# Layer with gated linear attention, gated recurrence branch and feed-forward network

A Trainium2 kernel in raw Bass, and a series of changes to it. Each change is traced through the code, then its result is given.

The kernel runs one layer over 1024 tokens: a norm, gated linear attention with four heads, a recurrent branch of twelve tiles, their merge, an output projection, a feed-forward part and a final norm. Weights arrive as numbered units in two alternating slots; the activation engine rounds each into `w_hi`, the vector engine puts the remainder in `w_lo`, and the tensor engine sums three partial products into the PSUM tensors `pp[0]` to `pp[3]`. Within a head, eight pairs of chunks pass through `tr_ps`, `at_ps`, `ds_ps` and `o_ps`, which lie in `pp[2]` and `pp[3]`, while the state sits in `s_raw`, `s_hi` and `s_lo`. Each engine runs its own program, and counting semaphores such as `unit_done`, `ps_free`, `s_updated` and `o_ready` order the programs. A wait on an engine's own count orders its successive accesses to one buffer.

## The inputs

The reference program's inputs, by name, type and shape:

~~~text
x: float32 [1, 1024, 1024]
attn_norm: float32 [1, 1024]
w_in: float32 [1, 1024, 7824]
gla_wf2: float32 [1, 16, 512]
gla_bf2: float32 [1, 512]
gla_onorm: float32 [1, 256]
gla_wo: float32 [1, 1024, 1024]
lru_conv_w: float32 [1, 4, 1344]
lru_conv_b: float32 [1, 1344]
lru_wa: float32 [1, 8, 168, 168]
lru_ba: float32 [1, 1344]
lru_wx: float32 [1, 8, 168, 168]
lru_bx: float32 [1, 1344]
lru_a_param: float32 [1, 1344]
lru_wo: float32 [1, 1344, 1024]
w_out: float32 [1, 1024, 1024]
ffn_norm: float32 [1, 1024]
ffn_wup: float32 [1, 1024, 6144]
ffn_conv_w: float32 [1, 3, 6144]
ffn_conv_b: float32 [1, 6144]
ffn_wdown: float32 [1, 3072, 1024]
final_norm: float32 [1024]
~~~

## The kernel

This version passes the check below. Parts that the changes do not touch are left out, as marked.

~~~python
from contextlib import ExitStack
import concourse.bass as bass
from concourse import mybir
F32 = mybir.dt.float32
F32R = mybir.dt.float32r
ALU = mybir.AluOpType
ACT = mybir.ActivationFunctionType
P = 128
D = 1024
S = 1024
KD = D // P
HALF = 512
EPS = 1e-6
HEADS, DK, DV, CHUNK = 4, 128, 256, 64
RANK = 16
PAIRS = S // P
GATE_NORM = 16.0
LW = 1344
BW = LW // 8
LT = 112
LTILES = LW // LT
LGROUPS = LTILES // 3
FF = 3 * D
FT = FF // P
C_Q = 0
C_K = C_Q + HEADS * DK
C_V = C_K + HEADS * DK
C_G = C_V + HEADS * DV
C_F = C_G + HEADS * DV
C_LX = C_F + RANK
C_LG = C_LX + LW
C_GA = C_LG + LW
C_GB = C_GA + D
U_F = 0
U_QKV0 = 1
U_HEAD = U_QKV0 + 4
U_G3 = U_HEAD + 6 * (HEADS - 1)
U_YA = U_G3 + 2
U_LRU = U_YA + 2 * KD
U_GB = U_LRU + 8 * LGROUPS
U_YB = U_GB + KD
U_OUT = U_YB + 2 * KD
U_UP = U_OUT + 2 * KD
U_DN = U_UP + 2 * FT
U_END = U_DN + 2 * FT
A_NORM, A_BF2, A_ONORM, A_FNORM, A_FB, A_W2 = 0, 8, 12, 14, 22, 70
N_A = A_W2 + 2 * FT
N_B = 4 * FT
L_W, L_B, L_BA, L_BX, L_AP = 0, 4 * LTILES, 5 * LTILES, 6 * LTILES, 7 * LTILES
N_L = 8 * LTILES
class Unit:
    def __init__(self, const, per=0, i=None, extra=(0, 0), apart=(0, 0)):
        self.const, self.per, self.i, self.extra, self.apart = const, per, i, extra, apart
    def __add__(self, n):
        return Unit(self.const + n, self.per, self.i, self.extra, self.apart)
    def value(self, const, per):
        return const if self.i is None else self.i * per + const
    def slot(self):
        return self.const % 2
    def done(self, n=1):
        return self.value(self.const + n, self.per)
    def loaded(self):
        return self.value(16 * (self.const // 2 + 1 + 3 * self.extra[0]), 8 * self.per + 48 * self.extra[1])
    def ps(self, n=0):
        return self.value(self.const // 2 + n - self.apart[0], self.per // 2 - self.apart[1])
def lru_unit(g, r):
    return Unit(U_LRU + r, 8, g, extra=(int(r >= 6), 1), apart=(int(r >= 8), 1))
def ffn_unit(j):
    apart = LGROUPS + 2 * KD
    return late_unit(U_UP + 2 * j, apart=apart) if isinstance(j, int) else late_unit(U_UP, 2, j, apart=apart)
def gb_uses(slot):
    return sum(1 for u in range(U_YB) if u % 2 == slot) - LGROUPS
def late_unit(const, per=0, i=None, apart=LGROUPS):
    return Unit(const, per, i, extra=(LGROUPS, 0), apart=(apart, 0))
class Order:
    def __init__(self, eng, sem):
        self.eng, self.sem, self.base, self.n = eng, sem, 0, 0
    def after(self, ins):
        ins.then_inc(self.sem, 1)
        self.n += 1
        self.eng.wait_ge(self.sem, self.base + self.n)
    def enter(self, i, per):
        self.saved = (self.base, self.n, per)
# ... lines 84 to 88 left out
def build(nc, x, attn_norm, w_in, gla_wf2, gla_bf2, gla_onorm, gla_wo, lru_conv_w, lru_conv_b,
# ... lines 90 to 93 left out
    with ctx:
        def sb(name, shape, dt=F32, scope=ctx):
            return scope.enter_context(nc.sbuf_tensor(name, shape, dt))
        def sem(name):
            return ctx.enter_context(nc.semaphore(name))
# ... lines 99 to 171 left out
        lc = sb("lc", [LT, 3, S], scope=lru)
        lru.close()
        mg = ExitStack()
        hl_lo = sb("hl_lo", [LT, LTILES, S], F32R, mg)
        t_b = sb("t_b", [P, KD, S], scope=mg)
        m = sb("m", [P, KD, S], scope=mg)
        mg.close()
        oscope = ExitStack()
        x2 = sb("x2", [P, KD, S], scope=oscope)
        xn2 = sb("xn2", [P, 2, S], scope=oscope)
        xr2 = sb("xr2", [P, 2, S], scope=oscope)
        oscope.close()
        fscope = ExitStack()
        hid = sb("hid", [P, FT, S], scope=fscope)
        ug = sb("ug", [P, S], scope=fscope)
        uv = sb("uv", [P, S], scope=fscope)
        ad_hi = sb("ad_hi", [P, 2, HALF], F32R, fscope)
        ad_lo = sb("ad_lo", [P, 2, HALF], F32R, fscope)
        fscope.close()
        h_scope.close()
        h2 = ExitStack()
        hl_hi = sb("hl_hi", [LT, LTILES, S], F32R, h2)
        yb = sb("yb", [P, S], scope=h2)
        ao_hi = sb("ao_hi", [P, 2, HALF], F32R, h2)
        ao_lo = sb("ao_lo", [P, 2, HALF], F32R, h2)
        h2.close()
        h3 = ExitStack()
        g_hi = sb("g_hi", [P, KD, S], F32R, h3)
        g_lo = sb("g_lo", [P, KD, S], F32R, h3)
        h3.close()
        h4 = ExitStack()
        y = sb("y", [P, KD, S], scope=h4)
        final_gain = sb("final_gain", [P, D], scope=h4)
        junk = sb("junk", [P, S], scope=h4)
        h4.close()
        pp = [ctx.enter_context(nc.psum_tensor(f"pp{i}", [P, 1024], F32)) for i in range(4)]
        at_ps, o_ps = pp[2][:, 0:P], pp[2][:, HALF:HALF + DV]
        tr_ps, ds_ps = pp[3][:, 0:P + DV], pp[3][:, HALF:2 * HALF]
        m_dram = nc.dram_tensor("m_scratch", [P, KD, S], F32, kind="Internal").ap()
        x2_dram = nc.dram_tensor("x2_scratch", [P, KD, S], F32, kind="Internal").ap()
# ... lines 212 to 292 left out
        def gla_q(t, p, c):
            return t[:, p * 256 + c * P:p * 256 + (c + 1) * P]
        def gla_q_tokens(t, p):
            return t[:, p * 256:p * 256 + 384].rearrange("a (c x) -> a c x", x=192)[:, :, 0:CHUNK]
# ... lines 297 to 299 left out
        def chunks(t, c):
            return t[:, :].rearrange("a (p x) -> a p x", x=P)[:, :, c * CHUNK:(c + 1) * CHUNK]
        def f32(ap):
            return ap.bitcast(F32)
        def cols(src, c0, n):
            return src[0].rearrange("(k p) e -> p k e", p=P)[:, :, ds(c0, n)]
# ... lines 306 to 330 left out
            def load_cols(u, w, c0, n=P):
                load(u, cols(w, c0, n), shape=(KD, n))
# ... lines 333 to 387 left out
        def _(pool):
# ... lines 389 to 395 left out
            nc.gpsimd.affine_select(out=causal[:, :], in_=causal[:, :], compare_op=ALU.is_ge, fill=0.0,
                                    base=0, pattern=[[1, P]], channel_multiplier=-1).then_inc(setup, 1)
            pool.wait_ge(setup, 6)
            nc.gpsimd.memset(causal[0:CHUNK, CHUNK:P], 0.0).then_inc(setup, 1)
# ... lines 400 to 403 left out
            with pool.Fori(0, LGROUPS) as g:
                for r in (6, 7):
                    u = lru_unit(g, r)
                    pool.wait_ge(w_split, u.done(-1))
                    pool.sem_inc(gate_slots_freed, 1)
                    nc.gpsimd.memset(w_raw[:, u.slot(), :], 0.0).then_inc(zeroed, 1)
# ... lines 410 to 426 left out
        def _(act):
            order = Order(act, act_order)
            fn = nc.scalar.activation
            def round_unit(u):
                act.wait_ge(w_loaded[u.slot()], u.loaded())
                if u.const >= 2:
                    act.wait_ge(unit_done, u.done(-1))
                fn(w_hi[:, u.slot(), :], w_raw[:, u.slot(), :], ACT.Copy).then_inc(w_rounded, 1)
            def rsqrt_seed(n0, n1, nth):
                act.wait_ge(ms_ready, nth)
                order.after(fn(rs[:, n0:n1], ms[:, n0:n1], ACT.Ln))
                fn(rs[:, n0:n1], rs[:, n0:n1], ACT.Exp, scale=-0.5).then_inc(rs0_ready, 1)
            def round_transposed(dst, xr, t, nth):
                act.wait_ge(xr_ready, nth)
                fn(dst[:, :, t * P:(t + 1) * P], xr[:, t % 2, :].rearrange("p (k c) -> p k c", c=P),
                   ACT.Copy).then_inc(xr_rounded, 1)
# ... lines 443 to 446 left out
            for t in range(KD):
                act.wait_ge(x_loaded[t], 16)
                fn(h_lo[:, t, :], x_in[:, t, :], ACT.Square, accum_out=sumsq[:, t:t + 1]).then_inc(squared, 1)
                if t % 4 == 3:
                    rsqrt_seed(t - 3, t + 1, t // 4 + 1)
            round_unit(Unit(U_F))
            for t in range(KD):
                round_transposed(h_hi, xr1, t, t + 1)
            round_unit(Unit(U_QKV0))
            def gla_gate(u, h, d):
                act.wait_ge(unit_done, (u + d).done())
                fn(sg[:, d, :], pp[(u + d).slot()][:, :], ACT.Tanh, scale=0.5).then_inc(g_tanh, 1)
            def gla_qkv(u, h, final):
                act.wait_ge(z_ready, h + 1)
                fn(g1[:, :], pp[2][:, :], ACT.Abs, bias=vec_a[:, ds(h + A_BF2, 1)]).then_inc(z_abs, 1)
                act.wait_ge(z_abs, h + 1)
                order.after(fn(g1[:, :], g1[:, :], ACT.Exp, scale=-1.0))
                fn(g1[:, :], g1[:, :], ACT.Ln, bias=1.0).then_inc(sp_ready, 1)
                round_unit(u + 1)
                if final:
                    rsqrt_seed(0, PAIRS, h + 2)
                act.wait_ge(cum_ready, h + 1)
                fn(g1[:, :], cum[:, :], ACT.Exp, scale=1.0 / GATE_NORM).then_inc(gates_ready, 1)
                fn(g2[:, :], cum[:, :], ACT.Exp, scale=-1.0 / GATE_NORM).then_inc(gates_ready, 1)
                fn(decay[:, :], cum[:, CHUNK - 1:S:CHUNK], ACT.Exp, scale=1.0 / GATE_NORM)
                act.wait_ge(bdiff_ready, h + 1)
                fn(ks[:, :], ks[:, :], ACT.Exp, scale=1.0 / GATE_NORM).then_inc(gates_ready, 1)
                act.wait_ge(ps_free[u.slot()], u.ps(1))
                fn(q_chunks(q_hi, 0), chunks(g1, 0), ACT.Copy)
                fn(q_chunks(q_hi, 1), chunks(g1, 1), ACT.Copy).then_inc(qk_rounded, 1)
                round_unit(u + 2)
                act.wait_ge(ps_free[(u + 1).slot()], (u + 1).ps(1))
                fn(k_hi[:, :], g2[:, :], ACT.Copy).then_inc(qk_rounded, 1)
                round_unit(u + 3)
                for d in range(2):
                    v = u + (2 + d)
                    act.wait_ge(unit_done, v.done())
                    if d == 0 and final:
                        act.wait_ge(oT_ready, h * 2)
                    fn(vo[:, :, d * P:(d + 1) * P], pp[v.slot()][:, :].rearrange("p (n c) -> p n c", c=P),
                       ACT.Copy).then_inc(ps_free[v.slot()], 1)
                    if d == 0:
                        round_unit(u + 4)
            def gla_steps(u, h):
                for p in range(PAIRS):
                    n = h * PAIRS + p
                    if p % 4 == 0:
                        round_unit(u + (1 + p // 4))
                    act.wait_ge(tr_ready, n + 1)
                    if p:
                        act.wait_ge(o_ready, n)
                    fn(kt_hi[0:CHUNK, 0, :], tr_ps[0:CHUNK, 0:P], ACT.Copy)
                    fn(kt_hi[CHUNK:P, 1, :], tr_ps[CHUNK:P, 0:P], ACT.Copy)
                    fn(v_hi[:, :], tr_ps[:, P:], ACT.Copy).then_inc(kv_rounded, 1)
                    act.wait_ge(at_masked, n + 1)
                    fn(at_hi[:, :], at_raw[:, :], ACT.Copy).then_inc(at_rounded, 1)
                    if p == 5:
                        gla_gate(u, h, 0)
                    act.wait_ge(s_updated, n * 2 + 1)
                    fn(s_hi[:, 1, :], s_raw[:, :], ACT.Copy).then_inc(s_rounded, 1)
                    act.wait_ge(o_ready, n + 1)
                    order.after(fn(vo[:, p, :], o_ps, ACT.Copy))
                    fn(squares[:, :], vo[:, p, :], ACT.Square, accum_out=sumsq[:, p:p + 1]).then_inc(o_stored, 1)
                    act.wait_ge(s_updated, n * 2 + 2)
                    fn(s_hi[:, 0, :], s_raw[:, :], ACT.Copy).then_inc(s_rounded, 1)
                gla_gate(u, h, 1)
            gla_qkv(Unit(U_QKV0), 0, False)
# ... lines 514 to 519 left out
            rsqrt_seed(0, PAIRS, 2 + HEADS)
            act.wait_ge(og_ready, 2 * HEADS)
            for k in range(KD):
                fn(og_hi[:, k, :], og_raw[:, k, :], ACT.Copy).then_inc(og_rounded, 1)
            with act.Fori(0, KD) as c:
                u = Unit(U_YA, 2, c)
                round_unit(u + 1)
                act.wait_ge(unit_done, u.done())
                act.wait_ge(ps_free[(u + 1).slot()], (u + 1).ps())
                fn(t_a[:, :], pp[u.slot()][:, :], ACT.Tanh, scale=0.5).then_inc(ps_free[u.slot()], 1)
                round_unit(u + 2)
            act.wait_ge(m_stored, 16 * KD)
            with act.Fori(0, LGROUPS) as g:
                order.enter(g, 3)
                for r in range(6):
                    round_unit(lru_unit(g, r + 1))
                    if r >= 3:
                        u = lru_unit(g, r)
                        act.wait_ge(unit_done, u.done())
                        fn(hl[:, ds(g * 3 + (r - 3), 1), :].rearrange("p a s -> p (a s)"),
                           pp[u.slot()][0:LT, :], ACT.Gelu_apprx_tanh).then_inc(ps_free[u.slot()], 1)
                round_unit(lru_unit(g, 7))
                act.wait_ge(xc_split, g * 3 + 1)
                for o in range(3):
                    if o == 2:
# ... lines 545 to 559 left out
            with act.Fori(0, KD // 2) as c:
                for r in range(2):
                    u = late_unit(U_GB + r, 2, c)
                    round_unit(u + 1)
                    act.wait_ge(unit_done, u.done())
                    fn(t_b[:, ds(c * 2 + r, 1), :].rearrange("p a s -> p (a s)"), pp[u.slot()][:, :],
                       ACT.Tanh, scale=0.5).then_inc(ps_free[u.slot()], 1)
# ... lines 567 to 576 left out
            def contract(raw, a_hi, nk, u0, scale, ready, nth, last):
                for half in range(2):
                    def step(kk, r, more=True):
                        k = kk * 2 + r
                        u = late_unit(u0 + half * nk + r, 2, kk) if not isinstance(kk, int) else \
                            late_unit(u0 + half * nk + 2 * kk + r)
                        if half == 0:
                            act.wait_ge(ready, k + 1)
                        act.wait_ge(unit_done, u.done(-1))
                        fn(a_hi[:, u.slot(), :], raw[:, ds(k, 1), half * HALF:(half + 1) * HALF].rearrange(
                            "p a s -> p (a s)"), ACT.Copy, scale=scale).then_inc(a_rounded, 1)
                        if more:
                            round_unit(u + 1)
                    end = nk // 2 - (1 if last and half else 0)
                    with act.Fori(0, end) as kk:
                        step(kk, 0)
                        step(kk, 1)
                    if last and half:
                        step(end, 0)
                        step(end, 1, more=False)
            contract(m, ao_hi, KD, U_OUT, 0.5, m_ready, 0, False)
            for t in range(KD):
                act.wait_ge(acc_stored, t + 1)
                act.wait_ge(squared, KD + t)
                fn(yb[:, :], x2[:, t, :], ACT.Square, accum_out=sumsq[:, t:t + 1]).then_inc(squared, 1)
                if t % 4 == 3:
                    rsqrt_seed(t - 3, t + 1, 2 + HEADS + t // 4 + 1)
            for t in range(KD):
                round_transposed(g_hi, xr2, t, KD + t + 1)
            act.wait_ge(x2_saved, 16 * KD)
            def ffn_tile(j):
                u = ffn_unit(j)
                round_unit(u + 1)
                act.wait_ge(unit_done, u.done())
                if not isinstance(j, int):
                    act.wait_ge(hid_ready, j)
                fn(ug[:, :], pp[u.slot()][:, :], ACT.Identity, scale=vec_a[:, ds(j + A_W2, 1)],
                   bias=vec_a[:, ds(j + A_FB, 1)]).then_inc(u_first, 1)
                round_unit(u + 2)
                act.wait_ge(ps_free[u.slot()], u.ps(1))
                fn(ug[:, :], ug[:, :], ACT.Gelu_apprx_tanh).then_inc(u_gelu, 1)
                v = u + 1
                act.wait_ge(unit_done, v.done())
                fn(uv[:, :], pp[v.slot()][:, :], ACT.Identity, scale=vec_a[:, ds(j + (A_W2 + FT), 1)],
                   bias=vec_a[:, ds(j + (A_FB + FT), 1)]).then_inc(u_first, 1)
            ffn_tile(0)
            with act.Fori(1, FT) as j:
                ffn_tile(j)
            contract(hid, ad_hi, FT, U_DN, 1.0, hid_ready, 2 * KD, True)
            for t in range(KD):
                act.wait_ge(acc_stored, KD + t + 1)
                act.wait_ge(squared, 2 * KD + t)
                fn(junk[:, :], y[:, t, :], ACT.Square, accum_out=sumsq[:, t:t + 1]).then_inc(squared, 1)
                if t % 4 == 3:
                    rsqrt_seed(t - 3, t + 1, 4 + HEADS + t // 4 + 1)
        @block.vector
        def _(dve):
            order = Order(dve, dve_order)
            after = order.after
            ts, tt, stt = nc.vector.tensor_scalar, nc.vector.tensor_tensor, nc.vector.scalar_tensor_tensor
            copy = nc.vector.tensor_copy
            def split_unit(u):
                dve.wait_ge(w_rounded, u.done())
                tt(w_lo[:, u.slot(), :], w_raw[:, u.slot(), :], f32(w_hi[:, u.slot(), :]),
                   ALU.subtract).then_inc(w_split, 1)
            def rsqrt(n0, n1, width, sums, nth):
                dve.wait_ge(*sums)
# ... lines 644 to 650 left out
            def norm_transposed(src, xn, xr, gain0, dst_hi, dst_lo, base):
                gain = vec_a[:, gain0:gain0 + KD].unsqueeze(2).broadcast_to([P, KD, P])
                def scale(t):
                    if t >= 2:
                        dve.wait_ge(xT_ready, base + t - 1)
                    ts(xn[:, t % 2, :], src[:, t, :], rs[:, t:t + 1], None, ALU.mult).then_inc(xn_ready, 1)
                scale(0)
                scale(1)
                for t in range(KD):
                    dve.wait_ge(xT_ready, base + t + 1)
                    tt(xr[:, t % 2, :].rearrange("p (k c) -> p k c", c=P),
                       pp[t % 4][:, :].rearrange("p (k c) -> p k c", c=P), gain, ALU.mult).then_inc(xr_ready, 1)
                    if t + 2 < KD:
                        scale(t + 2)
                    dve.wait_ge(xr_ready, base + t + 1)
                    dve.wait_ge(xr_rounded, base + t + 1)
                    tt(dst_lo[:, :, t * P:(t + 1) * P], xr[:, t % 2, :].rearrange("p (k c) -> p k c", c=P),
                       f32(dst_hi[:, :, t * P:(t + 1) * P]), ALU.subtract).then_inc(xT_split, 1)
                dve.wait_ge(xT_split, base + KD)
            dve.wait_ge(vecs_T, 3)
            copy(vec_a[:, :], pp[0][:, 0:N_A]).then_inc(vecs, 1)
            copy(vec_b[:, :], pp[1][:, 0:N_B]).then_inc(vecs, 1)
            copy(vec_l[:, :], pp[2][0:LT, 0:N_L]).then_inc(vecs, 1)
            dve.wait_ge(vecs, 3)
            ts(onorm_half[:, :], vec_a[:, A_ONORM:A_FNORM], 0.5, None, ALU.mult)
            ts(half_b[:, :], vec_l[:, L_BA:L_AP], 0.5, None, ALU.mult)
            e, s, z, poly = (soft[:, n, :] for n in range(4))
            dve.wait_ge(soft_e, 1)
# ... lines 679 to 706 left out
            def gla_qkv(u, h, final):
                bias = vec_a[:, ds(h + A_BF2, 1)]
                dve.wait_ge(z_abs, h + 1)
                ts(cum[:, :], pp[2][:, :], bias, 0.0, ALU.add, ALU.min).then_inc(z_free, 1)
                dve.wait_ge(z_free, h + 1)
                dve.wait_ge(sp_ready, h + 1)
                after(tt(cum[:, :], cum[:, :], g1[:, :], ALU.subtract))
                for n in range(S // CHUNK):
                    part = cum[:, n * CHUNK:(n + 1) * CHUNK]
                    scan = nc.vector.tensor_tensor_scan(part, ones[:, :], part, 0.0, ALU.mult, ALU.add)
                scan.then_inc(cum_ready, 1)
                dve.wait_ge(cum_ready, h + 1)
                by_chunk = cum[:, :].rearrange("p (n c) -> p n c", c=CHUNK)
                tt(ks[:, :].rearrange("p (n c) -> p n c", c=CHUNK),
                   by_chunk[:, :, CHUNK - 1:CHUNK].broadcast_to([P, S // CHUNK, CHUNK]), by_chunk,
                   ALU.subtract).then_inc(bdiff_ready, 1)
                split_unit(u + 1)
                if final:
                    rsqrt(0, PAIRS, DV, (o_stored, h * PAIRS), h + 2)
                    tt(vo[:, :, :], vo[:, :, :], rs[:, :].unsqueeze(2).broadcast_to([P, PAIRS, DV]),
                       ALU.mult).then_inc(on_ready, 1)
                dve.wait_ge(gates_ready, h * 3 + 1)
                dve.wait_ge(unit_done, u.done())
                stt(g1[:, :], pp[u.slot()][:, :], DK ** -0.5, g1[:, :], ALU.mult, ALU.mult).then_inc(ps_free[u.slot()], 1)
                dve.wait_ge(qk_rounded, h * 2 + 1)
                for c in range(2):
                    tt(q_chunks(q_lo, c), chunks(g1, c), f32(q_chunks(q_hi, c)), ALU.subtract)
                split_unit(u + 2)
                k = u + 1
                dve.wait_ge(gates_ready, h * 3 + 3)
                dve.wait_ge(unit_done, k.done())
                tt(g2[:, :], pp[k.slot()][:, :], g2[:, :], ALU.mult)
                tt(ks[:, :], pp[k.slot()][:, :], ks[:, :], ALU.mult).then_inc(ps_free[k.slot()], 1)
                dve.wait_ge(qk_rounded, h * 2 + 2)
                tt(k_lo[:, :], g2[:, :], f32(k_hi[:, :]), ALU.subtract).then_inc(qk_split, 1)
                split_unit(u + 3)
                if final:
                    gla_final(h - 1)
                split_unit(u + 4)
            def gla_final(h):
                for d, ps in ((0, pp[3]), (1, pp[2])):
                    dve.wait_ge(oT_ready, h * 2 + (d + 1))
                    stt(og_raw[:, ds(h * 2 + d, 1), :].rearrange("p a s -> p (a s)"), ps[:, :],
                        onorm_half[:, d:d + 1], sg[:, d, :], ALU.mult, ALU.mult).then_inc(og_ready, 1)
            def gla_gate(u, h, d):
                dve.wait_ge(g_tanh, h * 2 + (d + 1))
                stt(sg[:, d, :], sg[:, d, :], 1.0, pp[(u + d).slot()][:, :], ALU.add,
                    ALU.mult).then_inc(ps_free[(u + d).slot()], 1)
            def gla_steps(u, h, more=True):
                nc.vector.memset(s_raw[:, :], 0.0)
                nc.vector.memset(f32(s_hi[:, 0, :]), 0.0)
                nc.vector.memset(f32(s_lo[:, 0, :]), 0.0).then_inc(s_cleared, 1)
                dve.wait_ge(s_cleared, h + 1)
                for p in range(PAIRS):
                    n = h * PAIRS + p
                    if p % 4 == 0:
                        split_unit(u + (1 + p // 4))
                    if p == 4 and more:
                        forget_weights(h + 1)
                    dve.wait_ge(kv_rounded, n + 1)
                    for c in range(2):
                        rows = slice(c * CHUNK, (c + 1) * CHUNK)
                        tt(kt_lo[rows, c, :], tr_ps[rows, 0:P], f32(kt_hi[rows, c, :]), ALU.subtract)
                    dve.wait_ge(at_ready, n + 1)
                    tt(v_lo[:, :], tr_ps[:, P:], f32(v_hi[:, :]), ALU.subtract).then_inc(kv_split, 1)
                    nc.vector.copy_predicated(at_raw[:, :], causal[:, :].bitcast(mybir.dt.uint32),
                                              at_ps).then_inc(at_masked, 1)
                    dve.wait_ge(at_rounded, n + 1)
                    tt(at_lo[:, :], at_raw[:, :], f32(at_hi[:, :]), ALU.subtract).then_inc(at_split, 1)
                    if p == 5:
                        gla_gate(u, h, 0)
                    dve.wait_ge(ds_ready, n + 1)
                    for c in range(2):
                        slot = 1 - c
                        stt(s_raw[:, :], s_raw[:, :], decay[:, 2 * p + c:2 * p + c + 1],
                            ds_ps[:, c * DV:(c + 1) * DV], ALU.mult, ALU.add).then_inc(s_updated, 1)
                        dve.wait_ge(s_updated, n * 2 + (c + 1))
                        dve.wait_ge(s_rounded, n * 2 + (c + 1))
                        tt(s_lo[:, slot, :], s_raw[:, :], f32(s_hi[:, slot, :]), ALU.subtract).then_inc(s_split, 1)
                gla_gate(u, h, 1)
            nc.vector.memset(at_raw[:, :], 0.0)
# ... lines 788 to 798 left out
            gla_final(HEADS - 1)
            dve.wait_ge(og_ready, 2 * HEADS)
            for k in range(KD):
                dve.wait_ge(og_rounded, k + 1)
                tt(og_lo[:, k, :], og_raw[:, k, :], f32(og_hi[:, k, :]), ALU.subtract).then_inc(og_split, 1)
            with dve.Fori(0, KD) as c:
# ... lines 805 to 808 left out
                dve.wait_ge(ps_free[u.slot()], u.ps(1))
                dve.wait_ge(unit_done, wo.done())
                stt(m_a[:, ds(c, 1), :].rearrange("p a s -> p (a s)"), t_a[:, :], 1.0,
                    pp[wo.slot()][:, :], ALU.add, ALU.mult).then_inc(ps_free[wo.slot()], 1)
            dve.wait_ge(m_stored, 16 * KD)
            with dve.Fori(0, LGROUPS) as g:
                order.enter(g, 3 * 4 + 3 * 8)
                for r in range(7):
                    split_unit(lru_unit(g, r + 1))
                    if r < 3:
                        u = lru_unit(g, r)
                        ps = pp[u.slot()]
                        def col(at):
                            return vec_l[:, ds(g * 3 + (at + r), 1)]
                        dve.wait_ge(unit_done, u.done())
                        if r:
                            dve.wait_ge(xc_split, g * 3 + r)
                        after(ts(conv[:, :], ps[0:LT, :], col(L_W + 3 * LTILES), col(L_B), ALU.mult, ALU.add))
                        after(stt(conv[:, 1:], ps[0:LT, :S - 1], col(L_W + 2 * LTILES), conv[:, 1:], ALU.mult, ALU.add))
                        after(stt(conv[:, 2:], ps[0:LT, :S - 2], col(L_W + LTILES), conv[:, 2:], ALU.mult, ALU.add))
                        stt(conv[:, 3:], ps[0:LT, :S - 3], col(L_W), conv[:, 3:], ALU.mult,
                            ALU.add).then_inc(ps_free[u.slot()], 1)
                        dve.wait_ge(ps_free[u.slot()], u.ps(1))
                        after(copy(xc_hi[:, r, :], conv[:, :]))
                        tt(xc_lo[:, r, :], conv[:, :], f32(xc_hi[:, r, :]), ALU.subtract).then_inc(xc_split, 1)
                for o in range(3):
                    A, B, C = la[:, o, :], lb[:, o, :], lc[:, o, :]
# ... lines 836 to 858 left out
            def branch_b(i, n, u):
                c = i * 2 + n
                dve.wait_ge(unit_done, u.done())
                stt(yb[:, :], t_b[:, ds(c, 1), :].rearrange("p a s -> p (a s)"), 1.0, pp[2 + n][:, :],
                    ALU.add, ALU.mult).then_inc(yb_free[n], 1)
                dve.wait_ge(yb_free[n], i + 1)
                merged = m[:, ds(c, 1), :].rearrange("p a s -> p (a s)")
                tt(merged, merged, yb[:, :], ALU.add).then_inc(m_ready, 1)
                dve.wait_ge(m_ready, c + 1)
# ... lines 868 to 879 left out
            def contract(raw, a_hi, a_lo, nk, u0, scale, nth, last, residual, stored):
                for half in range(2):
                    def split_act(kk, r):
                        k = kk * 2 + r
                        slot = (u0 + r) % 2
                        dve.wait_ge(a_rounded, k + (nth + half * nk + 1))
                        stt(a_lo[:, slot, :], raw[:, ds(k, 1), half * HALF:(half + 1) * HALF].rearrange(
                            "p a s -> p (a s)"), scale, f32(a_hi[:, slot, :]), ALU.mult,
                            ALU.subtract).then_inc(a_split, 1)
                    def unit(kk, r):
                        return late_unit(u0 + half * nk + 2 * kk + r) if isinstance(kk, int) else \
                            late_unit(u0 + half * nk + r, 2, kk)
                    def store(t0):
                        for t in range(4):
                            dve.wait_ge(unit_done, u0 + (t0 // 4 + 1) * nk)
                            tt(residual[:, t0 + t, :], pp[t][:, :], residual[:, t0 + t, :],
                               ALU.add).then_inc(acc_stored, 1)
                    split_act(0, 0)
                    if half:
                        store(0)
                    split_unit(unit(0, 1))
                    split_act(0, 1)
                    split_unit(unit(0, 2))
                    end = nk // 2 - (1 if last and half else 0)
                    with dve.Fori(1, end) as kk:
                        for r in range(2):
                            split_act(kk, r)
                            split_unit(unit(kk, r + 1))
                    if last and half:
                        split_act(end, 0)
                        split_unit(unit(end, 1))
                        split_act(end, 1)
                    if not half:
                        dve.wait_ge(*stored)
                store(4)
                dve.wait_ge(acc_stored, nth // (2 * KD) * KD + KD)
# ... lines 916 to 943 left out
        def _(pe):
            mm = nc.tensor.matmul
            def split_product(dst, s_hi_, s_lo_, m_hi_, m_lo_, start, stop):
                mm(dst, s_hi_, m_hi_, start=start, stop=False)
                mm(dst, s_hi_, m_lo_, start=False, stop=False)
                return mm(dst, s_lo_, m_hi_, start=False, stop=stop)
# ... lines 950 to 955 left out
            def project(u, a_hi, a_lo, n=P, parts=range(8), wait_k=None):
                if 0 in parts:
                    begin(u)
                for part in parts:
                    half, k0 = part // 4, 2 * (part % 4)
                    for k in (k0, k0 + 1):
                        if wait_k and half == 0:
                            pe.wait_ge(wait_k, k + 1)
                        tok = slice(half * HALF, (half + 1) * HALF)
                        last = split_product(pp[u.slot()][0:n, tok], *weights(u, k, n), a_hi[:, k, tok],
                                             a_lo[:, k, tok], k == 0, k == KD - 1)
                if 7 in parts:
                    last.then_inc(unit_done, 1)
            def transpose_tiles(xn, base, free):
                for t in range(KD):
                    pe.wait_ge(xn_ready, base + t + 1)
                    if t >= 4:
                        pe.wait_ge(xr_ready, base + t - 3)
                    elif free:
                        pe.wait_ge(*free)
                    for k in range(KD):
                        last = nc.tensor.transpose(pp[t % 4][:, k * P:(k + 1) * P],
# ... lines 978 to 984 left out
            transpose_tiles(xn1, 0, (vecs, 3))
            pe.wait_ge(xT_split, KD)
            project(Unit(U_F), h_hi, h_lo)
            def gla_qkv(u, h, final):
                pe.wait_ge(wf_ready, h + 1)
                if final:
                    pe.wait_ge(o_stored, h * PAIRS)
                else:
                    pe.wait_ge(ps_free[0], 1)
                for half in range(2):
                    tok = slice(half * HALF, (half + 1) * HALF)
                    last = split_product(pp[2][:, tok], wf_hi[:, :], wf_lo[:, :], f_hi[:, tok], f_lo[:, tok],
                                         True, True)
                last.then_inc(z_ready, 1)
                project(u, h_hi, h_lo)
                project(u + 1, h_hi, h_lo)
                if final:
                    gla_final(h - 1)
                project(u + 2, h_hi, h_lo)
                project(u + 3, h_hi, h_lo)
            def gla_final(h):
                pe.wait_ge(on_ready, h + 1)
                pe.wait_ge(s_updated, (h + 1) * (2 * PAIRS))
                for d, ps in ((0, pp[3]), (1, pp[2])):
                    for p in range(PAIRS):
                        last = nc.tensor.transpose(ps[:, p * P:(p + 1) * P], vo[:, p, d * P:(d + 1) * P], ident[:, :])
                    last.then_inc(oT_ready, 1)
            def gla_steps(u, h):
                pe.wait_ge(qk_split, h + 1)
                for v in (0, 1):
                    w = u + (v - 2)
                    pe.wait_ge(ps_free[w.slot()], w.ps(1))
                pe.wait_ge(z_free, h + 1)
                pe.wait_ge(w_split, u.done())
                for p in range(PAIRS):
                    n = h * PAIRS + p
                    tok = slice(p * P, (p + 1) * P)
                    if p:
                        pe.wait_ge(kv_split, n)
                    nc.tensor.transpose(tr_ps[:, 0:P], ks[:, tok], ident[:, :])
                    nc.tensor.transpose(tr_ps[:, P:2 * P], vo[:, p, 0:P], ident[:, :])
                    nc.tensor.transpose(tr_ps[:, 2 * P:], vo[:, p, P:], ident[:, :]).then_inc(tr_ready, 1)
                    if p:
                        pe.wait_ge(at_masked, n)
                    split_product(at_ps, k_hi[:, tok], k_lo[:, tok], gla_q_tokens(q_hi, p), gla_q_tokens(q_lo, p),
                                  True, True).then_inc(at_ready, 1)
                    g = u + p // 4
                    project(g, h_hi, h_lo, parts=[2 * (p % 4)])
                    pe.wait_ge(kv_split, n + 1)
                    if p:
                        pe.wait_ge(s_updated, n * 2)
                    for c in range(2):
                        last = split_product(ds_ps[:, c * DV:(c + 1) * DV], kt_hi[:, c, :], kt_lo[:, c, :],
                                             v_hi[:, :], v_lo[:, :], True, True)
                    last.then_inc(ds_ready, 1)
                    project(g, h_hi, h_lo, parts=[2 * (p % 4) + 1])
                    if p:
                        pe.wait_ge(o_stored, n)
                    pe.wait_ge(at_split, n + 1)
                    split_product(o_ps, at_hi[:, :], at_lo[:, :], v_hi[:, :], v_lo[:, :], True, False)
                    if p:
                        pe.wait_ge(s_split, n * 2)
                    else:
                        pe.wait_ge(s_cleared, h + 1)
                    split_product(o_ps, gla_q(q_hi, p, 0), gla_q(q_lo, p, 0), s_hi[:, 0, :], s_lo[:, 0, :], False, False)
                    pe.wait_ge(s_split, n * 2 + 1)
                    split_product(o_ps, gla_q(q_hi, p, 1), gla_q(q_lo, p, 1), s_hi[:, 1, :], s_lo[:, 1, :],
                                  False, True).then_inc(o_ready, 1)
            gla_qkv(Unit(U_QKV0), 0, False)
            with pe.Fori(0, HEADS - 1) as h:
                gla_steps(Unit(U_HEAD, 6, h), h)
                gla_qkv(Unit(U_HEAD + 2, 6, h), h + 1, True)
            gla_steps(Unit(U_G3), HEADS - 1)
# ... lines 1058 to 1062 left out
            with pe.Fori(0, LGROUPS) as g:
                for r in range(6):
                    project(lru_unit(g, r), h_hi, h_lo, n=LT)
                wa, wx = lru_unit(g, 6), lru_unit(g, 7)
                pe.wait_ge(w_split, wx.done())
                pe.wait_ge(xc_split, g * 3 + 3)
                for o in range(3):
                    tiles = range(max(0, o - 1), min(2, o + 1) + 1)
                    for u, ps, ready, free in ((wa, pp[2], ra_ready, ra_free), (wx, pp[3], rx_ready, rx_free)):
                        if o:
                            pe.wait_ge(free, g * 3 + o)
                        for half in range(2):
                            tok = slice(half * HALF, (half + 1) * HALF)
                            for k in tiles:
                                c0 = k * 3 * LT + o * LT
                                last = split_product(
                                    ps[0:LT, tok], w_hi[0:LT, u.slot(), c0:c0 + LT], w_lo[0:LT, u.slot(), c0:c0 + LT],
                                    xc_hi[:, k, tok], xc_lo[:, k, tok], k == tiles[0], k == tiles[-1])
                        last.then_inc(ready, 1)
                pe.wait_ge(ra_ready, g * 3 + 3)
                pe.sem_inc(unit_done, 1)
                pe.wait_ge(rx_ready, g * 3 + 3)
                pe.sem_inc(unit_done, 1)
            with pe.Fori(0, KD // 2) as c:
                for r in range(2):
                    project(late_unit(U_GB + r, 2, c), h_hi, h_lo)
            pe.wait_ge(rx_free, LTILES)
            with pe.Fori(0, KD // 2) as c:
                for n in range(2):
                    for r in range(2):
                        u = late_unit(U_YB + 2 * n + r, 4, c)
                        pe.wait_ge(w_split, u.done())
                        for k in range(6):
                            pe.wait_ge(hl_split, 6 * r + k + 1)
                            for half in range(2):
                                tok = slice(half * HALF, (half + 1) * HALF)
                                last = split_product(pp[2 + n][:, tok], *weights(u, k, P, LT), hl_hi[:, 6 * r + k, tok],
                                                     hl_lo[:, 6 * r + k, tok], r + k == 0, r == 1 and k == 5)
                        last.then_inc(unit_done, 1)
            def contract(a_hi, a_lo, nk, u0, nth, free):
                for half in range(2):
                    def step(kk, r, first=False, final=False):
                        u = late_unit(u0 + half * nk + 2 * kk + r) if isinstance(kk, int) else \
                            late_unit(u0 + half * nk + r, 2, kk)
                        pe.wait_ge(w_split, u.done())
                        pe.wait_ge(a_split, kk * 2 + (nth + half * nk + r + 1))
                        for t in range(4):
                            if first and half:
                                pe.wait_ge(acc_stored, nth // (2 * KD) * KD + t + 1)
                            elif first:
                                for wait in free[t]:
                                    pe.wait_ge(*wait)
                            tok = slice(t * P, (t + 1) * P)
                            for c in range(2):
                                col = slice(c * HALF, (c + 1) * HALF)
                                last = split_product(
                                    pp[t][:, col], a_hi[:, u.slot(), tok], a_lo[:, u.slot(), tok],
                                    w_hi[:, u.slot(), col], w_lo[:, u.slot(), col], first, final)
                        last.then_inc(unit_done, 1)
                    step(0, 0, first=True)
                    step(0, 1)
                    with pe.Fori(1, nk // 2 - 1) as kk:
                        step(kk, 0)
                        step(kk, 1)
                    step(nk // 2 - 1, 0)
                    step(nk // 2 - 1, 1, final=True)
            contract(ao_hi, ao_lo, KD, U_OUT, 0,
                     [[(ps_free[0], gb_uses(0))], [(ps_free[1], gb_uses(1))], [(yb_free[0], 4)], [(yb_free[1], 4)]])
            transpose_tiles(xn2, KD, (acc_stored, KD))
            pe.wait_ge(xT_split, 2 * KD)
            with pe.Fori(0, FT) as j:
                for n in range(2):
# ... lines 1135 to 1138 left out
_INS = ["x", "attn_norm", "w_in", "gla_wf2", "gla_bf2", "gla_onorm", "gla_wo", "lru_conv_w", "lru_conv_b",
        "lru_wa", "lru_ba", "lru_wx", "lru_bx", "lru_a_param", "lru_wo", "w_out", "ffn_norm", "ffn_wup",
        "ffn_conv_w", "ffn_conv_b", "ffn_wdown", "final_norm"]
def kernel(**inputs):
# ... lines 1143 to 1148 left out
    for name in _INS:
        a = _np.ascontiguousarray(inputs[name])
        arrays[f"in_{name}_dram"] = a
        args.append(nc.dram_tensor(f"in_{name}_dram", a.shape, _mybir.dt.from_np(a.dtype), kind="ExternalInput").ap())
    out = nc.dram_tensor("out_dram", (1, S, D), _mybir.dt.float32, kind="ExternalOutput").ap()
# ... lines 1154 to 1157 left out
~~~

## The check

Each version is built for the chip and then run in the instruction-level simulator with its race detector on. The run must end, and the outputs must be finite and agree with the reference within bounds. A version can fail by a data race (a PSUM bank conflict among them), a semaphore race, a deadlock, NaN or inf, wrong values, a read of memory that it has not written, or a refusal by the build. The simulator fills memory that was never written with NaN and refuses most reads of bytes that still belong to an earlier tile.

## Change 1, to the kernel above

~~~diff
--- before.py
+++ after.py
@@ -65,9 +65,6 @@
         return self.value(self.const // 2 + n - self.apart[0], self.per // 2 - self.apart[1])
 def lru_unit(g, r):
     return Unit(U_LRU + r, 8, g, extra=(int(r >= 6), 1), apart=(int(r >= 8), 1))
-def ffn_unit(j):
-    apart = LGROUPS + 2 * KD
-    return late_unit(U_UP + 2 * j, apart=apart) if isinstance(j, int) else late_unit(U_UP, 2, j, apart=apart)
 def gb_uses(slot):
     return sum(1 for u in range(U_YB) if u % 2 == slot) - LGROUPS
 def late_unit(const, per=0, i=None, apart=LGROUPS):
@@ -455,6 +452,7 @@
             round_unit(Unit(U_QKV0))
             def gla_gate(u, h, d):
                 act.wait_ge(unit_done, (u + d).done())
+                act.wait_ge(og_ready, h * 2)
                 fn(sg[:, d, :], pp[(u + d).slot()][:, :], ACT.Tanh, scale=0.5).then_inc(g_tanh, 1)
             def gla_qkv(u, h, final):
                 act.wait_ge(z_ready, h + 1)
@@ -493,8 +491,7 @@
                     if p % 4 == 0:
                         round_unit(u + (1 + p // 4))
                     act.wait_ge(tr_ready, n + 1)
-                    if p:
-                        act.wait_ge(o_ready, n)
+                    act.wait_ge(o_ready, n)
                     fn(kt_hi[0:CHUNK, 0, :], tr_ps[0:CHUNK, 0:P], ACT.Copy)
                     fn(kt_hi[CHUNK:P, 1, :], tr_ps[CHUNK:P, 0:P], ACT.Copy)
                     fn(v_hi[:, :], tr_ps[:, P:], ACT.Copy).then_inc(kv_rounded, 1)
@@ -604,12 +601,11 @@
             for t in range(KD):
                 round_transposed(g_hi, xr2, t, KD + t + 1)
             act.wait_ge(x2_saved, 16 * KD)
-            def ffn_tile(j):
-                u = ffn_unit(j)
+            with act.Fori(0, FT) as j:
+                u = late_unit(U_UP, 2, j, apart=LGROUPS + 2 * KD)
                 round_unit(u + 1)
                 act.wait_ge(unit_done, u.done())
-                if not isinstance(j, int):
-                    act.wait_ge(hid_ready, j)
+                act.wait_ge(hid_ready, j)
                 fn(ug[:, :], pp[u.slot()][:, :], ACT.Identity, scale=vec_a[:, ds(j + A_W2, 1)],
                    bias=vec_a[:, ds(j + A_FB, 1)]).then_inc(u_first, 1)
                 round_unit(u + 2)
@@ -619,9 +615,6 @@
                 act.wait_ge(unit_done, v.done())
                 fn(uv[:, :], pp[v.slot()][:, :], ACT.Identity, scale=vec_a[:, ds(j + (A_W2 + FT), 1)],
                    bias=vec_a[:, ds(j + (A_FB + FT), 1)]).then_inc(u_first, 1)
-            ffn_tile(0)
-            with act.Fori(1, FT) as j:
-                ffn_tile(j)
             contract(hid, ad_hi, FT, U_DN, 1.0, hid_ready, 2 * KD, True)
             for t in range(KD):
                 act.wait_ge(acc_stored, KD + t + 1)
@@ -753,6 +746,8 @@
                 stt(sg[:, d, :], sg[:, d, :], 1.0, pp[(u + d).slot()][:, :], ALU.add,
                     ALU.mult).then_inc(ps_free[(u + d).slot()], 1)
             def gla_steps(u, h, more=True):
+                dve.wait_ge(o_ready, h * PAIRS)
+                dve.wait_ge(s_rounded, h * (2 * PAIRS))
                 nc.vector.memset(s_raw[:, :], 0.0)
                 nc.vector.memset(f32(s_hi[:, 0, :]), 0.0)
                 nc.vector.memset(f32(s_lo[:, 0, :]), 0.0).then_inc(s_cleared, 1)
@@ -821,8 +816,7 @@
                         def col(at):
                             return vec_l[:, ds(g * 3 + (at + r), 1)]
                         dve.wait_ge(unit_done, u.done())
-                        if r:
-                            dve.wait_ge(xc_split, g * 3 + r)
+                        dve.wait_ge(xc_split, g * 3 + r)
                         after(ts(conv[:, :], ps[0:LT, :], col(L_W + 3 * LTILES), col(L_B), ALU.mult, ALU.add))
                         after(stt(conv[:, 1:], ps[0:LT, :S - 1], col(L_W + 2 * LTILES), conv[:, 1:], ALU.mult, ALU.add))
                         after(stt(conv[:, 2:], ps[0:LT, :S - 2], col(L_W + LTILES), conv[:, 2:], ALU.mult, ALU.add))
@@ -1024,28 +1018,24 @@
                     nc.tensor.transpose(tr_ps[:, 0:P], ks[:, tok], ident[:, :])
                     nc.tensor.transpose(tr_ps[:, P:2 * P], vo[:, p, 0:P], ident[:, :])
                     nc.tensor.transpose(tr_ps[:, 2 * P:], vo[:, p, P:], ident[:, :]).then_inc(tr_ready, 1)
-                    if p:
-                        pe.wait_ge(at_masked, n)
+                    pe.wait_ge(at_masked, n)
                     split_product(at_ps, k_hi[:, tok], k_lo[:, tok], gla_q_tokens(q_hi, p), gla_q_tokens(q_lo, p),
                                   True, True).then_inc(at_ready, 1)
                     g = u + p // 4
                     project(g, h_hi, h_lo, parts=[2 * (p % 4)])
                     pe.wait_ge(kv_split, n + 1)
-                    if p:
-                        pe.wait_ge(s_updated, n * 2)
+                    pe.wait_ge(s_updated, n * 2)
                     for c in range(2):
                         last = split_product(ds_ps[:, c * DV:(c + 1) * DV], kt_hi[:, c, :], kt_lo[:, c, :],
                                              v_hi[:, :], v_lo[:, :], True, True)
                     last.then_inc(ds_ready, 1)
                     project(g, h_hi, h_lo, parts=[2 * (p % 4) + 1])
-                    if p:
-                        pe.wait_ge(o_stored, n)
+                    if p == 0:
+                        pe.wait_ge(s_cleared, h + 1)
+                    pe.wait_ge(o_stored, n)
                     pe.wait_ge(at_split, n + 1)
                     split_product(o_ps, at_hi[:, :], at_lo[:, :], v_hi[:, :], v_lo[:, :], True, False)
-                    if p:
-                        pe.wait_ge(s_split, n * 2)
-                    else:
-                        pe.wait_ge(s_cleared, h + 1)
+                    pe.wait_ge(s_split, n * 2)
                     split_product(o_ps, gla_q(q_hi, p, 0), gla_q(q_lo, p, 0), s_hi[:, 0, :], s_lo[:, 0, :], False, False)
                     pe.wait_ge(s_split, n * 2 + 1)
                     split_product(o_ps, gla_q(q_hi, p, 1), gla_q(q_lo, p, 1), s_hi[:, 1, :], s_lo[:, 1, :],
@@ -1069,8 +1059,7 @@
                 for o in range(3):
                     tiles = range(max(0, o - 1), min(2, o + 1) + 1)
                     for u, ps, ready, free in ((wa, pp[2], ra_ready, ra_free), (wx, pp[3], rx_ready, rx_free)):
-                        if o:
-                            pe.wait_ge(free, g * 3 + o)
+                        pe.wait_ge(free, g * 3 + o)
                         for half in range(2):
                             tok = slice(half * HALF, (half + 1) * HALF)
                             for k in tiles:
@@ -1089,6 +1078,7 @@
             pe.wait_ge(rx_free, LTILES)
             with pe.Fori(0, KD // 2) as c:
                 for n in range(2):
+                    pe.wait_ge(yb_free[n], c)
                     for r in range(2):
                         u = late_unit(U_YB + 2 * n + r, 4, c)
                         pe.wait_ge(w_split, u.done())
~~~

The change makes many waits that were skipped on a first pass unconditional, adds waits on `og_ready`, `o_ready`, `s_rounded` and `yb_free`, moves the `s_cleared` wait earlier, and folds `ffn_tile(0)` into its loop. Two things are to be checked: whether every newly awaited count is reached without work queued behind that wait, and whether `s_hi` and `s_lo` are cleared only between one head's last use and the next head's first read.

`PAIRS` is 8. Each pair raises `o_ready`, `at_masked` and `o_stored` once and `s_updated`, `s_split` and `s_rounded` twice. At `p` zero the waits ask for 8h or 16h, which is what heads 0 to h-1 leave. `og_ready` at `h * 2` is filled by `gla_final(h - 1)` inside `gla_qkv` for head h, ahead of the steps that wait. `yb_free[n]` at `c` counts earlier trips of `branch_b`, `xc_split` and `free` at `g * 3` count earlier groups, and `hid_ready` at 0 passes. The memsets behind `s_cleared` stand before the vector engine's first `kv_rounded` wait. No count needs work queued behind its wait.

The tensor engine last reads slot 0 of `s_hi` and `s_lo` in head h-1 in the second product into `o_ps` at `p` 7; the third product takes `o_ready` to 8h. The last rounding into slot 0 takes `s_rounded` to 16h. The vector engine awaits both before its memsets. The last memset raises `s_cleared` to h+1, which the tensor engine awaits before any `o_ps` product of head h.

Verdict: it passes the check.

Result: the version passed the check.

## Change 2, on top of change 1

~~~diff
--- before.py
+++ after.py
@@ -452,7 +452,6 @@
             round_unit(Unit(U_QKV0))
             def gla_gate(u, h, d):
                 act.wait_ge(unit_done, (u + d).done())
-                act.wait_ge(og_ready, h * 2)
                 fn(sg[:, d, :], pp[(u + d).slot()][:, :], ACT.Tanh, scale=0.5).then_inc(g_tanh, 1)
             def gla_qkv(u, h, final):
                 act.wait_ge(z_ready, h + 1)
@@ -491,7 +490,8 @@
                     if p % 4 == 0:
                         round_unit(u + (1 + p // 4))
                     act.wait_ge(tr_ready, n + 1)
-                    act.wait_ge(o_ready, n)
+                    if p:
+                        act.wait_ge(o_ready, n)
                     fn(kt_hi[0:CHUNK, 0, :], tr_ps[0:CHUNK, 0:P], ACT.Copy)
                     fn(kt_hi[CHUNK:P, 1, :], tr_ps[CHUNK:P, 0:P], ACT.Copy)
                     fn(v_hi[:, :], tr_ps[:, P:], ACT.Copy).then_inc(kv_rounded, 1)
@@ -1008,13 +1008,12 @@
                 for v in (0, 1):
                     w = u + (v - 2)
                     pe.wait_ge(ps_free[w.slot()], w.ps(1))
+                pe.wait_ge(og_ready, h * 2)
                 pe.wait_ge(z_free, h + 1)
-                pe.wait_ge(w_split, u.done())
                 for p in range(PAIRS):
                     n = h * PAIRS + p
                     tok = slice(p * P, (p + 1) * P)
-                    if p:
-                        pe.wait_ge(kv_split, n)
+                    pe.wait_ge(kv_split, n)
                     nc.tensor.transpose(tr_ps[:, 0:P], ks[:, tok], ident[:, :])
                     nc.tensor.transpose(tr_ps[:, P:2 * P], vo[:, p, 0:P], ident[:, :])
                     nc.tensor.transpose(tr_ps[:, 2 * P:], vo[:, p, P:], ident[:, :]).then_inc(tr_ready, 1)
~~~

The change moves the `og_ready` wait from the activation engine's `gla_gate` to the tensor engine's `gla_steps`, drops the `w_split` wait there, skips `o_ready` at `p` zero and makes `kv_split` unconditional. Two things are to be checked: whether `gla_final` has read `pp[2]` and `pp[3]` before `at_ps` and `tr_ps` are written, and whether `sg` is overwritten only after `gla_final` has read it.

`gla_final(h - 1)` on the vector engine reads `pp[3]`, then `pp[2]`, raising `og_ready` once for each, so 2h means that both reads are over. `tr_ps` lies in `pp[3]` and `at_ps` in `pp[2]`. The tensor engine passes `pe.wait_ge(og_ready, h * 2)` before the pair loop, ahead of the first write to either. The transposes that feed `gla_final` were issued in `gla_qkv`, so the count is reached.

`gla_gate` writes `sg` after `act.wait_ge(unit_done, (u + d).done())`. Unit u receives its part 7 at `p` 3, behind the tensor engine's `og_ready` wait. That `unit_done` value therefore implies `og_ready` at 2h, and the old `sg` has been read.

At `p` zero, `kt_hi` and `v_hi` are written after `tr_ready` reaches 8h+1. The Trainium skill's TensorE page states that matmuls complete in program order, so head h-1's products have read both buffers. `kv_split` stands at 8h by then. The transposes that followed the `w_split` wait read `ks` and `vo`, not weights, and each unit's projection still calls `begin(u)`, on which it relies for its weights.

Verdict: it passes the check.

Result: the version passed the check.

## Change 3, on top of change 2

~~~diff
--- before.py
+++ after.py
@@ -452,6 +452,7 @@
             round_unit(Unit(U_QKV0))
             def gla_gate(u, h, d):
                 act.wait_ge(unit_done, (u + d).done())
+                act.wait_ge(og_ready, h * 2)
                 fn(sg[:, d, :], pp[(u + d).slot()][:, :], ACT.Tanh, scale=0.5).then_inc(g_tanh, 1)
             def gla_qkv(u, h, final):
                 act.wait_ge(z_ready, h + 1)
@@ -490,8 +491,7 @@
                     if p % 4 == 0:
                         round_unit(u + (1 + p // 4))
                     act.wait_ge(tr_ready, n + 1)
-                    if p:
-                        act.wait_ge(o_ready, n)
+                    act.wait_ge(o_ready, n)
                     fn(kt_hi[0:CHUNK, 0, :], tr_ps[0:CHUNK, 0:P], ACT.Copy)
                     fn(kt_hi[CHUNK:P, 1, :], tr_ps[CHUNK:P, 0:P], ACT.Copy)
                     fn(v_hi[:, :], tr_ps[:, P:], ACT.Copy).then_inc(kv_rounded, 1)
@@ -1023,18 +1023,21 @@
                     g = u + p // 4
                     project(g, h_hi, h_lo, parts=[2 * (p % 4)])
                     pe.wait_ge(kv_split, n + 1)
-                    pe.wait_ge(s_updated, n * 2)
+                    if p:
+                        pe.wait_ge(s_updated, n * 2)
                     for c in range(2):
                         last = split_product(ds_ps[:, c * DV:(c + 1) * DV], kt_hi[:, c, :], kt_lo[:, c, :],
                                              v_hi[:, :], v_lo[:, :], True, True)
                     last.then_inc(ds_ready, 1)
                     project(g, h_hi, h_lo, parts=[2 * (p % 4) + 1])
-                    if p == 0:
-                        pe.wait_ge(s_cleared, h + 1)
-                    pe.wait_ge(o_stored, n)
+                    if p:
+                        pe.wait_ge(o_stored, n)
                     pe.wait_ge(at_split, n + 1)
                     split_product(o_ps, at_hi[:, :], at_lo[:, :], v_hi[:, :], v_lo[:, :], True, False)
-                    pe.wait_ge(s_split, n * 2)
+                    if p:
+                        pe.wait_ge(s_split, n * 2)
+                    else:
+                        pe.wait_ge(s_cleared, h + 1)
                     split_product(o_ps, gla_q(q_hi, p, 0), gla_q(q_lo, p, 0), s_hi[:, 0, :], s_lo[:, 0, :], False, False)
                     pe.wait_ge(s_split, n * 2 + 1)
                     split_product(o_ps, gla_q(q_hi, p, 1), gla_q(q_lo, p, 1), s_hi[:, 1, :], s_lo[:, 1, :],
~~~

The change restores `og_ready` and unconditional `o_ready` waits on the activation engine, and on the tensor engine limits `s_updated`, `o_stored` and `s_split` to nonzero `p` and moves `s_cleared` after the first `o_ps` product. Two things are to be checked: whether a head's first writes to `ds_ps` and `o_ps` follow the previous head's last reads, and whether the cleared `s_hi` and `s_lo` are visible before their first read.

`ds_ps` is last read in head h-1 by the `stt` into `s_raw` at `p` 7, which takes `s_updated` to 16h. In the next `gla_qkv` the tensor engine runs `gla_final(h - 1)`, whose wait on `(h + 1) * (2 * PAIRS)` is 16h for that argument. `o_ps` is last read by the copy into `vo`; `order.after` waits for it, and the square behind it takes `o_stored` to 8h. The same `gla_qkv` has, before its first product, `pe.wait_ge(o_stored, h * PAIRS)`, which is 8h. Both waits precede `gla_steps`, so the `s_updated` and `o_stored` waits skipped at `p` zero repeated them. Head 0 has no previous head.

The third memset raises `s_cleared`, and the vector queue is strictly FIFO, so the count h+1 covers all three and head h-1's `s_split` steps queued before them. At `p` zero the first `o_ps` product reads only `at_hi`, `at_lo`, `v_hi` and `v_lo`. The `else` wait stands before the second product, the first to read slot 0. Slot 1 is read only after `s_split` at `n * 2 + 1`. The restored activation waits ask 2h and 8h, both filled before head h's pairs.

Verdict: it passes the check.

Result: the version passed the check.

## Change 4, on top of change 2

~~~diff
--- before.py
+++ after.py
@@ -452,6 +452,7 @@
             round_unit(Unit(U_QKV0))
             def gla_gate(u, h, d):
                 act.wait_ge(unit_done, (u + d).done())
+                act.wait_ge(og_ready, h * 2)
                 fn(sg[:, d, :], pp[(u + d).slot()][:, :], ACT.Tanh, scale=0.5).then_inc(g_tanh, 1)
             def gla_qkv(u, h, final):
                 act.wait_ge(z_ready, h + 1)
@@ -490,8 +491,7 @@
                     if p % 4 == 0:
                         round_unit(u + (1 + p // 4))
                     act.wait_ge(tr_ready, n + 1)
-                    if p:
-                        act.wait_ge(o_ready, n)
+                    act.wait_ge(o_ready, n)
                     fn(kt_hi[0:CHUNK, 0, :], tr_ps[0:CHUNK, 0:P], ACT.Copy)
                     fn(kt_hi[CHUNK:P, 1, :], tr_ps[CHUNK:P, 0:P], ACT.Copy)
                     fn(v_hi[:, :], tr_ps[:, P:], ACT.Copy).then_inc(kv_rounded, 1)
@@ -594,7 +594,6 @@
             contract(m, ao_hi, KD, U_OUT, 0.5, m_ready, 0, False)
             for t in range(KD):
                 act.wait_ge(acc_stored, t + 1)
-                act.wait_ge(squared, KD + t)
                 fn(yb[:, :], x2[:, t, :], ACT.Square, accum_out=sumsq[:, t:t + 1]).then_inc(squared, 1)
                 if t % 4 == 3:
                     rsqrt_seed(t - 3, t + 1, 2 + HEADS + t // 4 + 1)
~~~

The change restores the `og_ready` and unconditional `o_ready` waits on the activation engine and removes the `squared` wait before each `ACT.Square` into `yb`. Two things are to be checked: whether successive writes of `yb` on that engine are ordered by what remains, and whether each `sumsq` column is complete before `rsqrt` reads it.

`fn(yb[:, :], x2[:, t, :], ACT.Square, ...)` writes the whole of `yb` on each of eight trips. Before it remains `act.wait_ge(acc_stored, t + 1)`, a count that the vector engine raises in `store` after `unit_done`, independently of any square. The tensor engine finishes the first step of half 1 of `contract` only after `acc_stored` 1 to 4, and the activation engine's last steps there wait for units of that half, so for `t` 0 to 3 the waits pass at once. `rsqrt_seed` first comes after `t` 3. The square of `t` 1 thus writes `yb` with no wait on the square of `t` 0. The Trainium skill's ScalarE page states that back-to-back ACTIVATEs overlap, so queue order is not completion. These are two unordered writes of `yb`.

Each square fills its own `sumsq` column and still carries `.then_inc(squared, 1)`, and `rsqrt` begins with `dve.wait_ge(*sums)`. That place is unchanged. No printed line reads the squares left in `yb`, so nothing printed shows harm to a chip's outputs; the check's race detector still rejects the version.

Verdict: it fails with a data race.

Result: the version failed with a data race.

~~~text
RaceCondition: Single-core race (core 0)
WRITE(yb) without proper synchronization with prior op WRITE(yb) which is Activation instruction #569, but this WRITE is only synchronized with Activation instructions through #565.
Prior Instruction I-1512 : ACT Activation wait:S[acc_stored]>=1 out=[dt.float32@yb_set:[[1024, 128], [1, 1024]], dt.float32@sumsq_set:[[8, 128], [1, 1]]] in=[dt.float32@x2_set:[[8192, 128], [1, 1024]], 0, 1, 0] func=ActivationFunctionType.Square  update:S[squared]++1
Current Instruction I-1514 : ACT Activation wait:S[acc_stored]>=2 out=[dt.float32@yb_set:[[1024, 128], [1, 1024]], dt.float32@sumsq_set+1:[[8, 128], [1, 1]]] in=[dt.float32@x2_set+1024:[[8192, 128], [1, 1024]], 0, 1, 0] func=ActivationFunctionType.Square  update:S[squared]++1
~~~

## Change 5, on top of change 2

~~~diff
--- before.py
+++ after.py
@@ -452,6 +452,7 @@
             round_unit(Unit(U_QKV0))
             def gla_gate(u, h, d):
                 act.wait_ge(unit_done, (u + d).done())
+                act.wait_ge(og_ready, h * 2)
                 fn(sg[:, d, :], pp[(u + d).slot()][:, :], ACT.Tanh, scale=0.5).then_inc(g_tanh, 1)
             def gla_qkv(u, h, final):
                 act.wait_ge(z_ready, h + 1)
@@ -490,8 +491,7 @@
                     if p % 4 == 0:
                         round_unit(u + (1 + p // 4))
                     act.wait_ge(tr_ready, n + 1)
-                    if p:
-                        act.wait_ge(o_ready, n)
+                    act.wait_ge(o_ready, n)
                     fn(kt_hi[0:CHUNK, 0, :], tr_ps[0:CHUNK, 0:P], ACT.Copy)
                     fn(kt_hi[CHUNK:P, 1, :], tr_ps[CHUNK:P, 0:P], ACT.Copy)
                     fn(v_hi[:, :], tr_ps[:, P:], ACT.Copy).then_inc(kv_rounded, 1)
@@ -618,7 +618,6 @@
             contract(hid, ad_hi, FT, U_DN, 1.0, hid_ready, 2 * KD, True)
             for t in range(KD):
                 act.wait_ge(acc_stored, KD + t + 1)
-                act.wait_ge(squared, 2 * KD + t)
                 fn(junk[:, :], y[:, t, :], ACT.Square, accum_out=sumsq[:, t:t + 1]).then_inc(squared, 1)
                 if t % 4 == 3:
                     rsqrt_seed(t - 3, t + 1, 4 + HEADS + t // 4 + 1)
~~~

The change restores the `og_ready` and unconditional `o_ready` waits on the activation engine and removes the `squared` wait before each `ACT.Square` into `junk`. Two things are to be checked: whether each `sumsq` column is complete before `rsqrt` reads it, and whether successive writes of `junk` on that engine are ordered by what remains.

Each square of the last loop writes its own column, `sumsq[:, t:t + 1]`, and still carries `.then_inc(squared, 1)`, which fires when the instruction completes. The two earlier loops leave `squared` at 16, and this one takes it to 24. `rsqrt` on the vector engine begins with `dve.wait_ge(*sums)`. The removed wait stood on the activation engine, so it had no part in that handover, and the columns remain guarded.

`junk` is one `[P, S]` buffer, and all eight squares write all of it. The wait left before them is `act.wait_ge(acc_stored, KD + t + 1)`: 9 for `t` 0 and 10 for `t` 1. The vector engine raises that count after adding a residual tile, in `store`, so it shows that `y[:, t, :]` is ready and says nothing of the previous square. `rsqrt_seed`, with its own waits, comes only after `t` 3. Between the squares of `t` 0 and `t` 1 no line waits for the first to complete, and both write `junk`: a data race. No printed line reads `junk`, so nothing printed shows harm to a chip's outputs, but the check's ordering rule is broken.

Verdict: it fails with a data race.

Result: the version failed with a data race.

~~~text
RaceCondition: Single-core race (core 0)
WRITE(junk) without proper synchronization with prior op WRITE(junk) which is Activation instruction #804, but this WRITE is only synchronized with Activation instructions through #799.
Prior Instruction I-1720 : ACT Activation wait:S[acc_stored]>=9 out=[dt.float32@junk_set:[[1024, 128], [1, 1024]], dt.float32@sumsq_set:[[8, 128], [1, 1]]] in=[dt.float32@y_set:[[8192, 128], [1, 1024]], 0, 1, 0] func=ActivationFunctionType.Square  update:S[squared]++1
Current Instruction I-1722 : ACT Activation wait:S[acc_stored]>=10 out=[dt.float32@junk_set:[[1024, 128], [1, 1024]], dt.float32@sumsq_set+1:[[8, 128], [1, 1]]] in=[dt.float32@y_set+1024:[[8192, 128], [1, 1024]], 0, 1, 0] func=ActivationFunctionType.Square  update:S[squared]++1
~~~

## Change 6, on top of change 2

~~~diff
--- before.py
+++ after.py
@@ -452,6 +452,7 @@
             round_unit(Unit(U_QKV0))
             def gla_gate(u, h, d):
                 act.wait_ge(unit_done, (u + d).done())
+                act.wait_ge(og_ready, h * 2)
                 fn(sg[:, d, :], pp[(u + d).slot()][:, :], ACT.Tanh, scale=0.5).then_inc(g_tanh, 1)
             def gla_qkv(u, h, final):
                 act.wait_ge(z_ready, h + 1)
@@ -490,8 +491,7 @@
                     if p % 4 == 0:
                         round_unit(u + (1 + p // 4))
                     act.wait_ge(tr_ready, n + 1)
-                    if p:
-                        act.wait_ge(o_ready, n)
+                    act.wait_ge(o_ready, n)
                     fn(kt_hi[0:CHUNK, 0, :], tr_ps[0:CHUNK, 0:P], ACT.Copy)
                     fn(kt_hi[CHUNK:P, 1, :], tr_ps[CHUNK:P, 0:P], ACT.Copy)
                     fn(v_hi[:, :], tr_ps[:, P:], ACT.Copy).then_inc(kv_rounded, 1)
@@ -816,7 +816,6 @@
                         def col(at):
                             return vec_l[:, ds(g * 3 + (at + r), 1)]
                         dve.wait_ge(unit_done, u.done())
-                        dve.wait_ge(xc_split, g * 3 + r)
                         after(ts(conv[:, :], ps[0:LT, :], col(L_W + 3 * LTILES), col(L_B), ALU.mult, ALU.add))
                         after(stt(conv[:, 1:], ps[0:LT, :S - 1], col(L_W + 2 * LTILES), conv[:, 1:], ALU.mult, ALU.add))
                         after(stt(conv[:, 2:], ps[0:LT, :S - 2], col(L_W + LTILES), conv[:, 2:], ALU.mult, ALU.add))
~~~

The change restores the `og_ready` and unconditional `o_ready` waits on the activation engine and removes the vector engine's `xc_split` wait before the first write of `conv` for each tile. Two things are to be checked: whether the subtraction into `xc_lo` has finished reading `conv` before the next tile overwrites it, and whether `xc_hi` and `xc_lo` are rewritten only after the previous group's matmuls have read them.

For each `r` below 3 the vector engine runs one `ts` and three `stt` into `conv`, copies `conv` to `xc_hi`, then reads `conv` again in the `tt` for `xc_lo`. `after` waits for the copy; the `tt` only raises `xc_split`. At `r` 1 follow `split_unit(lru_unit(g, r + 1))`, which waits for `w_rounded`, and `dve.wait_ge(unit_done, u.done())`. Neither depends on that `tt`: the tensor engine awaits `xc_split` only after six projections, at `g * 3 + 3`. Then `ts(conv[:, :], ...)` overwrites `conv` while the `tt` of `r` 0 is ordered by no wait. That is a data race on `conv`, already in group 0. What breaks here is the check's rule.

`xc_hi` and `xc_lo` of group g are written after `unit_done` covers `lru_unit(g, r)`. The tensor engine projects that unit after group g-1's products on them, having awaited `ra_ready` and `rx_ready` at all three tiles. That place holds.

Verdict: it fails with a data race.

Result: the version failed with a data race.

~~~text
RaceCondition: Single-core race (core 0)
WRITE(conv) without proper synchronization with prior op READ(conv) which is DVE instruction #581, but this WRITE is only synchronized with DVE instructions through #580.
Prior Instruction I-2589 : DVE TensorTensor wait:S[dve_order]>=R[DVE_tmp_2586] out=[dt.float32r@xc_lo_set:[[3072, 112], [1, 1024]]] in=[dt.float32@conv_set:[[1024, 112], [1, 1024]], dt.float32@xc_hi_set:[[3072, 112], [1, 1024]]] op=AluOpType.subtract  update:S[xc_split]++1
[cut]
~~~
